# A change to a kernel

A Trainium2 kernel in raw Bass. Each change is traced through the code before it is run; then its result is given, and at the end why.

## The inputs

From the reference program:

~~~python
D_MODEL = 1024
BATCH = 1
SEQ = 512
DEPTH = 1
D_MIX = D_MODEL
DIFF_WIDTH = D_MIX // 2
DIFF_HEADS = 4
DIFF_QK_DIM = 64
DIFF_V_DIM = DIFF_WIDTH // DIFF_HEADS
NSA_WIDTH = D_MIX - DIFF_WIDTH
NSA_HEADS = 8
NSA_HEAD_DIM = NSA_WIDTH // NSA_HEADS
NSA_KV_HEADS = 2
NSA_GROUP = NSA_HEADS // NSA_KV_HEADS
CMP_BLOCK = 32
CMP_STRIDE = 16
CMP_HIDDEN = 256
SEL_BLOCK = 64
SEL_TOPK = 8
N_LOCAL_BLOCKS = 2
FORCE_BONUS = 1000.0
WINDOW = 512
Q_BLOCK = 128
SEL_Q_BLOCK = 32
RMS_EPS = 1e-6
NEG_BIG = -1e30
COL_DIFF_Q = DIFF_HEADS * 2 * DIFF_QK_DIM
COL_DIFF_K = DIFF_HEADS * 2 * DIFF_QK_DIM
COL_DIFF_V = DIFF_WIDTH
COL_DIFF_Z = DIFF_WIDTH
COL_NSA_Q = NSA_WIDTH
COL_NSA_KV = 6 * NSA_KV_HEADS * NSA_HEAD_DIM
COL_NSA_Z = NSA_WIDTH
COL_NSA_GATE = 3 * NSA_HEADS
IN_COLS = COL_DIFF_Q + COL_DIFF_K + COL_DIFF_V + COL_DIFF_Z + COL_NSA_Q + COL_NSA_KV + COL_NSA_Z + COL_NSA_GATE
D_CONV = 512
CONV_K = 3
N_HEADS = 8
HEAD_DIM = 64
D_ATTN = N_HEADS * HEAD_DIM
N_IDX_HEADS = 8
def setup_inputs(seed=0):
    out = dict(first_inputs(seed))
    for name, value in second_inputs(seed + 1).items():
        if name != "x":
            out[name + "_2"] = value
    return out
def setup_inputs(seed=0):
    import zlib
    import numpy as np
    out = dict(_drawn_inputs(seed))
    spreads = {}
    factors = {'norm_g': 2.673,
     'diff_q_norm_g': 4.71,
     'diff_k_norm_g': 5.756,
     'diff_lambda_q1': 34.09,
     'diff_lambda_k2': 3.112,
     'diff_subln_g': 4.824,
     'nsa_q_norm_g': 8.0,
     'nsa_k_norm_g': 8.0,
     'cmp_pos': 3.667,
     'cmp_b1': 8.0,
     'g_mix_2': 2.696,
     'b_gate_2': 8.0,
     'g_ffn_2': 11.792,
     'g_final_2': 7.745,
     'rel_bias_2': 3.434}
    for name, (base, spread) in spreads.items():
        noise = np.random.default_rng([zlib.crc32(name.encode()), seed]).standard_normal(out[name].shape)
        drawn = base * np.exp(spread * noise) if base else spread * noise
        out[name] = __import__('jax').numpy.asarray(drawn.astype(out[name].dtype))
    for name, factor in factors.items():
        out[name] = (out[name] * factor).astype(out[name].dtype)
    return out
~~~

## The kernel

This version passes the check below. Parts that the changes do not touch are left out, as marked.

~~~python
import math
from collections import Counter
from contextlib import ExitStack
import concourse.bass as bass
import numpy as np
from concourse import mybir
P = 128
T = 512
D = 1024
NT = T // P
ND = D // P
DH = 64
DIFF_HEADS = 4
NSA_HEADS = 8
KVH = 2
GROUP = NSA_HEADS // KVH
CMP_BLOCK, CMP_STRIDE, CMP_HIDDEN = 32, 16, 256
NCMP = (T - CMP_BLOCK) // CMP_STRIDE + 1
# ... lines 19 to 21 left out
DSA_HEADS = 8
# ... lines 23 to 26 left out
LRING = 7
PRING = 3
LAG = 3
PIECE = 512
# ... lines 31 to 42 left out
K_IDENT, K_ONES, K_MASK, K_CMASK, K_CVALID, K_STEP, K_END = 0, 128, 256, 768, 896, 1024, 1032
def shape_constants():
# ... lines 45 to 61 left out
    onehot = ((np.arange(BUCKETS)[:, None] == bucket[None, :]) & ((n >= 0) & (n < T))[None, :]).astype(np.float32)
    return const, distance, onehot
class Tile:
    def __init__(self, c0, m, kind, idx):
        self.c0, self.m, self.kind, self.idx = c0, m, kind, idx
class Unit:
    def __init__(self, name, parts, nk, width, tiles, k0=0, first=True, last=True, act=False, token=False):
# ... lines 69 to 76 stand in the diff
    def rows_of(w, r0, nk, c0, width):
        return w[r0 * P:(r0 + nk) * P, c0:c0 + width].rearrange("(k p) n -> p k n", p=P)
    w1in, w2in = a["w_in"][0], a["w_in_2"][0]
# ... lines 80 to 82 left out
    def token_units(name, w, c0, kind, half, ktiles=ND, act=False):
# ... lines 84 to 88 left out
        return [Unit(name, [(rows_of(w, s, end - s, c0, 512), 0, 512)], end - s, 512, tiles, k0=s, first=s == 0,
                     last=end == ktiles, act=act, token=True)
# ... lines 91 to 95 left out
    dq_u, dk_u, nq_u, nz_u, z_u = ([feature_unit(name, w1in, c0, kind, j) for j in range(2)] for name, c0, kind in (
# ... lines 97 to 124 left out
    left = {b: [] for b in range(8)}
# ... lines 126 to 136 left out
        waits, left[b] = left[b], None
# ... lines 138 to 183 left out
        elif t.kind in AUX_COPY:
# ... lines 185 to 187 left out
        elif t.kind in ("cmp", "kik", "z", "nz"):
# ... lines 189 to 201 left out
        elif t.kind in ("branch_a", "branch_b"):
# ... lines 203 to 240 left out
    def project(us, banks, size, before=None):
        for u in us:
            started = False
            for j, t in enumerate(u.tiles):
                if u.first:
                    t.bank, t.waits = take(banks)
                for k in range(0, u.nk, size):
                    if before is not None:
                        before()
                    if not started and next_of[u.n] is not None:
                        emit("split", u=next_of[u.n], of=u)
                        if next_of[u.n].lo_by == "lo_dve":
                            for o in range(0, ND * 256, PIECE):
                                later(1 + o // PIECE, lambda nxt=next_of[u.n], o=o: emit("low_piece", u=nxt, o=o))
                    started = True
                    ks = range(k, min(k + size, u.nk))
                    end = ks[-1] == u.nk - 1
                    t.done = upto("tile_done") if end and u.last else None
                    unit_end = end and j == len(u.tiles) - 1
                    part = upto("part_done") if unit_end and not u.last else None
                    if unit_end:
                        u.used = ("part_done", part) if part else ("tile_done", t.done)
                    emit("matmuls", u=u, t=t, j=j, ks=ks, end=end, part=part, fresh=fresh[0])
                    if end and u.last:
                        evacuated(t)
                        if t.kind == "branch_b" and t.idx < 4:
                            split_source("merged", t.idx, "DVE")
                    tick()
            if u.last:
                follow(u)
                fresh[0] = None
# ... lines 272 to 279 left out
    def transposed_norm(gain, banks):
        ts = []
        for k in range(ND):
# ... lines 283 to 287 left out
            h_lo_at[gain, k] = ("h_lo_done", upto("h_lo_done"))
            left[t.bank] = [h_lo_at[gain, k]]
            ts.append(t)
# ... lines 291 to 301 stand in the diff
        for j in jobs[which]:
            j.n, j.r, j.t, j.pair = job_n, sub_n, t_n, pair_n
            j.nt = 1 if which == "diff" else 2
            job_n += 1
            sub_n += 0 if j.compressed else 2
# ... lines 307 to 312 left out
    def attend(which, n=1):
        for _ in range(n):
            k = step_at[which]
            if k < steps_left[which]:
                enter = None
                if which != "diff" and k == LAG:
# ... lines 319 to 325 stand in the diff
    for i in range(NT):
        emit("row", nth=0, half=1, i=i, res=0)
    left[COL_BANK] = [("col_done", 1)]
# ... lines 329 to 335 left out
        col_waits, left[COL_BANK] = left[COL_BANK], [("col_done", 2)]
# ... lines 337 to 343 left out
    RING4, RING2 = (0, 1, 2, 3), (0, 1)
# ... lines 345 to 347 left out
        t.bank, t.waits = 6, left[6] + left[7]
        for half in range(2):
# ... lines 350 to 359 left out
        left[7] = [("kc_done", 1)]
# ... lines 361 to 368 left out
        left[6] = [("kc_squares", 2)]
# ... lines 370 to 372 left out
        left[6] = left[7] = [("cmp_lg_done", b + 1)]
# ... lines 374 to 377 left out
    project(nq_u + [ng_u], RING4, 4)
    later(5, lambda: scores(0))
    later(9, lambda: scores(1))
    project([nk_u] + dv_u, RING4, 4)
# ... lines 382 to 388 stand in the diff
        done = [0]
        def before():
            done[0] += 1
            while step_at[which] * pieces < done[0] * steps:
                attend(which)
        return before
# ... lines 395 to 401 stand in the diff
        t = Tile(0, P, "heads", h)
        t.bank, t.waits = take(RING2)
        t.done = upto("tile_done")
        t.ve = upto("mix_done")
        left[t.bank] = [("mix_done", t.ve)]
# ... lines 407 to 419 left out
    last = jobs["nsa"][-1]
    left[4] = left[5] = [("lg_done", last.r + 2)]
    left[3] = left[6] = [("pt_done", last.t + 2)]
    left[2] = left[7] = [("o_out", NSA_HEADS // 2)]
# ... lines 424 to 432 left out
    left[4] = left[5] = left[6] = left[7] = None
    at_index = [0]
    def index():
        for _ in range(2):
            if at_index[0] < 3 * DSA_HEADS // 2:
                emit("index", m=at_index[0])
                at_index[0] += 1
        if at_index[0] == 3 * DSA_HEADS // 2:
            at_index[0] += 1
            emit("select")
    project(q_u, RING4, 4, index)
    project(cb_u + cc_u + cx_u, RING4, 4)
    pieces = [0]
    def among_gates():
        n = pieces[0]
# ... lines 448 to 454 stand in the diff
    attend("dsa", steps_left["dsa"])
    left[3] = left[6] = [("pt_done", t_n)]
    left[2] = left[7] = [("o_out", (NSA_HEADS + DSA_HEADS) // 2)]
    left[4] = left[5] = [("lg_done", sub_n)]
# ... lines 459 to 471 left out
    ffn_at = dict(tile=count["tile_done"], n=ffn_u[0].n, waits=[left[b] for b in range(4)])
# ... lines 473 to 476 left out
    left[0], left[1] = [("gsilu", NFF - 1)], [("gsilu", NFF)]
    left[2], left[3] = [("act_done", NFF - 1)], [("act_done", NFF)]
# ... lines 479 to 486 left out
    with ctx:
        def sb(name, shape, dt=F32):
            return ctx.enter_context(nc.sbuf_tensor(name, shape, dt))
# ... lines 490 to 497 left out
        w_hi = sb("w_hi", [P, 2, 2048], F32R)
        w_lo = sb("w_lo", [P, 2, 2048], F32R)
        h_hi = sb("h_hi", [P, ND, T], F32R)
        h_lo = sb("h_lo", [P, ND, T], F32R)
        xres = sb("xres", [P, NT, D])
        zs = sb("zs", [P, NT, D])
# ... lines 504 to 510 stand in the diff
        vc = sb("vc", [P, KVH, DH])
        ngt = sb("ngt", [P, NT, 24])
        vec_rows = PT[0:NROWS, 0, 0:P]
        onehot = PT[:, :, :].rearrange("p a n -> p (a n)")[0:BUCKETS, P:P + BIASW]
        bias_row = L[0:DSA_HEADS, 4:6, :].rearrange("p a n -> p (a n)")
        ident = const[:, K_IDENT:K_IDENT + P]
# ... lines 517 to 529 left out
        dq, dk, nq, dv, kd = (region(2048 * j, 4, T) for j in range(5))
        vd = region(10240, 2, NT, P)
        oacc = region(11264, NT, 512)
        causal_distance = region(13312, T)
# ... lines 534 to 544 left out
        junk_rows = region(14848, 2 * P)
        q2, k2, v2 = region(0, 4, T), region(2048, T), region(2560, NT, DH)
        pm = region(2816, 1280)
        bh = region(4096, DSA_HEADS, T)
# ... lines 549 to 561 left out
        def causal_window(i):
            return slice(T - P - P * i, T)
        def work_of(i):
            o = {1: 0, 2: 256, 3: 640}[i]
            return work[:, o:o + P * (i + 1)]
        def pm_of(i):
            o = P * (i * (i + 1) // 2)
# ... lines 569 to 586 stand in the diff
        raw_in = [sem("raw_in0"), sem("raw_in1")]
        hi_done, lo_done, part_done, tile_done = sem("hi_done"), sem("lo_done"), sem("part_done"), sem("tile_done")
        lo_dve = sem("lo_dve")
        sc_evac, ve_evac, res_done, branch_done = sem("sc_evac"), sem("ve_evac"), sem("res_done"), sem("branch_done")
        col_tr, col_done, setup_done, eps_done = sem("col_tr"), sem("col_done"), sem("setup_done"), sem("eps_done")
        lam_dot, lam_exp, zero_done = sem("lam_dot"), sem("lam_exp"), sem("zero_done")
# ... lines 593 to 597 left out
        s_done, lg_done, ex_done, p_done, coef_done = sem("s_done"), sem("lg_done"), sem("ex_done"), sem("p_done"), sem("coef_done")
        scale_done, tr_done, pt_done, pv_done = sem("scale_done"), sem("tr_done"), sem("pt_done"), sem("pv_done")
        diff_evac, o_out, mix_done = sem("diff_evac"), sem("o_out"), sem("mix_done")
# ... lines 601 to 603 left out
        diff_sums, diff_root, diff_recip, diff_out = sem("diff_sums"), sem("diff_root"), sem("diff_recip"), sem("diff_out")
# ... lines 605 to 629 left out
            return i + 1 if nth == 0 else NT + 2 * NT * (nth - 1) + NT * half + i + 1
        def normed_at(nth, i):
            return (NT + 1) * nth + i + 1
# ... lines 633 to 642 stand in the diff
                return nq[rows, job.g, toks], kd[rows, 2 * job.br + (job.g // 2 != c), 0:n]
            return q2[rows, job.g, toks], k2[rows, 0:n]
        block = ctx.enter_context(nc.Block())
        @block.sync
        def _(sp):
            def load(u):
                if u.n >= 2:
                    wait_free(sp, [(order[u.n - 2].lo_by, order[u.n - 2].lo_end)])
                if u.n == 0:
                    src, half = u.parts[0][0], u.nk // 2
                    sp.dma_start(slot(raw, 0, u)[:, 0:half, :], src[:, 0:half, :]).then_inc(w0_in, 16)
                    sp.dma_start(slot(raw, 0, u)[:, half:u.nk, :], src[:, half:u.nk, :]).then_inc(raw_in[0], 16)
                    return
                for src, c0, width in u.parts:
                    sp.dma_start(slot(raw, u.n, u)[:, :, c0:c0 + width], src).then_inc(raw_in[u.n % 2], 16)
            def small_loads():
                rows = [(R_MIX, a["g_mix_2"][0].rearrange("(r c) -> r c", c=P)),
# ... lines 660 to 666 left out
                def small(dst, src):
                    nonlocal n_small
                    sp.dma_start(dst, src).then_inc(small_in, 16)
# ... lines 670 to 672 left out
                for half in range(2):
                    cols = slice(DH * half, DH * half + DH)
# ... lines 675 to 689 left out
            for u in units_before_ffn:
# ... lines 691 to 697 left out
                if 1 <= u.n < 5:
                    kv, half = divmod(u.n - 1, 2)
                    w1 = a["cmp_w1"][0, kv].rearrange("(q p) n -> p q n", p=P)
                    sp.dma_start(cmp_w1[kv][half], w1[:, 8 * half:8 * half + 8, :]).then_inc(w1_in[u.n - 1], 16)
# ... lines 702 to 711 left out
            sp.dma_start(gfin, a["g_final_2"].to_broadcast([P, D])).then_inc(gfin_in, 16)
# ... lines 713 to 715 left out
            for half in range(2):
                cols = slice(512 * half, 512 * half + 512)
                sp.wait_ge(y_done, NT + half)
                sp.dma_start(out[0, T - P:T, cols], zs[:, NT - 1, cols]).then_inc(out_done, 16)
            sp.wait_ge(out_done, 16 * (NT + 1))
        @block.gpsimd
        def _(pool_e):
            def split_lo(u):
                size = u.nk * u.width
                for o in range(0, size, PIECE):
                    pool_e.wait_ge(hi_done, u.hi0 + o // PIECE + 1 if u.n == 0 else u.hi_end)
                    if u.n == 0 and o == 0:
                        pool_e.wait_ge(xn_done, NT + 1)
                    cols = slice(o, min(o + PIECE, size))
# ... lines 730 to 741 stand in the diff
                pool_e.wait_ge(recip_done, t.recip)
                pool_e.wait_ge(ve_evac, t.ve)
                r = scratch(t)
                x = dests[t.kind][:, t.idx, :]
                nc.gpsimd.tensor_tensor(kd[:, 2 * t.idx, :] if t.kind == "kd" else x, x, r, ALU.mult).then_inc(norm_done, 1)
            nc.gpsimd.memset(vc[:, :, :], 0.0).then_inc(zero_done, 1)
            split_lo(order[0])
            for kind, e in plan:
                if kind == "split" and e["u"].lo_by == "lo_done":
# ... lines 751 to 756 stand in the diff
                if kind == "attend" and e["which"] != "diff":
                    k = e["k"] - 1
                    if 0 <= k < len(jobs[e["which"]]) and not jobs[e["which"]][k].compressed:
                        scale(jobs[e["which"]][k])
# ... lines 761 to 765 left out
                if kind == "attended" and e["which"] == "nsa":
                    last = jobs["nsa"][-1]
                    pool_e.wait_ge(scratch_in, 16)
                    pool_e.wait_ge(s_done, last.r + 2)
                    pool_e.wait_ge(pv_done, last.n + 1)
                    pool_e.dma_start(bh, bass.AP(bias_dram.tensor, 0, [[1, P], [BIASW, DSA_HEADS], [1, T]]))\
                          .then_inc(bias_in, 16)
                if kind == "ffn":
                    n0 = e["n"]
                    def ffn_lo(n, value):
                        pool_e.wait_ge(hi_done, value)
                        for o in range(0, ND * 256, PIECE):
                            cols = slice(o, o + PIECE)
                            nc.gpsimd.tensor_tensor(w_lo[:, n % 2, cols], raw[:, n % 2, cols],
                                                    w_hi[:, n % 2, cols].bitcast(F32), ALU.subtract).then_inc(lo_done, 1)
# ... lines 781 to 784 left out
        def _(sc):
            act_fn = nc.scalar.activation
            def split_first(o):
                sc.wait_ge(raw_in[0] if o >= ND * 128 else w0_in, 16)
                act_fn(w_hi[:, 0, o:o + PIECE], raw[:, 0, o:o + PIECE], ACT.Copy).then_inc(hi_done, 1)
# ... lines 790 to 802 left out
            def evacuate(t):
# ... lines 804 to 831 left out
                if kind == "iq":
                    act_fn(iq[:, idx, :], src, ACT.Copy).then_inc(sc_evac, 1)
                if kind == "q2":
                    act_fn(q2[:, idx, :], src, ACT.Copy, scale=-(DH ** -0.5)).then_inc(sc_evac, 1)
                if kind in ("cb", "cc", "cx"):
                    dst = dict(cb=ya, cc=cc, cx=cx)[kind][:, idx, :]
                    act_fn(dst, src, ACT.Copy).then_inc(sc_evac, 1)
                if kind == "gate":
                    if idx == 0:
                        sc.wait_ge(ix_acc, 3 * DSA_HEADS)
# ... lines 842 to 845 left out
            def root(t):
                sc.wait_ge(aux_done, t.aux)
                act_fn(scratch(t), bank[t.aux_bank][:, :], ACT.Sqrt, bias=eps).then_inc(aux_root, 1)
            def row(nth, half, i, res):
# ... lines 850 to 860 left out
                act_fn(zs[:, i, part], xres[:, i, part], ACT.Square, accum_out=st[:, o:o + 1]).then_inc(squares, 1)
                if half:
# ... lines 863 to 865 left out
                    act_fn(st[:, ST_RS + i:ST_RS + i + 1], st[:, o:o + 1], ACT.Sqrt, scale=1.0 / D,
                           bias=st[:, ST_BASE + i:ST_BASE + i + 1] if nth > 0 else eps).then_inc(roots, 1)
            def attend(which, k):
# ... lines 869 to 881 stand in the diff
                        if t >= PRING:
                            sc.wait_ge(pv_done, t_end[t - PRING])
                        src = bank[T_BANKS[c]]
# ... lines 885 to 896 stand in the diff
                    act_fn(kc[:, :], bank[KEY_BANK][:, 0:2 * NCMP], ACT.Square).then_inc(kc_squares, 1)
                if part == 1:
                    sc.wait_ge(kc_avg, 1)
                    act_fn(kc[:, :], bank[KEY_BANK][:, P:P + 2 * NCMP], ACT.Sqrt, bias=eps).then_inc(kc_root, 1)
            def split_source_hi(what, m):
# ... lines 902 to 914 left out
                act_fn(h_hi[:, m, :], split_sources[what][m], ACT.Copy).then_inc(h_hi_done, 1)
            for kind, e in plan:
# ... lines 917 to 926 left out
                if kind == "transpose_norm":
                    if e["nth"] == 0:
                        sc.wait_ge(col_done, 1)
                    for t in e["tiles"]:
# ... lines 931 to 933 left out
                        act_fn(h_hi[:, t.idx, :], bank[t.bank][:, :], ACT.Copy,
                               scale=col[:, e["gain"] + t.idx:e["gain"] + t.idx + 1]).then_inc(h_hi_done, 1)
# ... lines 936 to 988 left out
        def _(ve):
            v = nc.vector
            count_ = [0]
            def chain(ins):
                ins.then_inc(dve_step, 1)
                count_[0] += 1
                ve.wait_ge(dve_step, count_[0])
            def spread(x, *dims):
                return bass.AP(x.tensor, x.offset, [list(x.ap[0])] + [list(d) for d in dims])
# ... lines 998 to 1019 left out
            def evacuate(t):
# ... lines 1021 to 1059 left out
                if kind == "branch_a":
# ... lines 1061 to 1063 left out
                    v.scalar_tensor_tensor(gate(idx), gate(idx), 1.0, src[:, :], ALU.add, ALU.mult).then_inc(branch_done, 1)
                if kind == "branch_b":
                    ve.wait_ge(tile_done, t.done)
                    chain(v.scalar_tensor_tensor(gate(8 + idx), gate(8 + idx), 1.0, src[:, :], ALU.add, ALU.mult))
                    v.tensor_tensor(gate(idx), gate(idx), gate(8 + idx), ALU.add).then_inc(branch_done, 1)
            def finish(t):
                if t.kind in NORM:
# ... lines 1071 to 1073 left out
                    if t.kind == "kd":
                        ve.wait_ge(recip_done, t.recip)
                        for kv in range(KVH):
                            rows, from_ = slice(DH * (1 - kv), DH * (1 - kv) + DH), slice(DH * kv, DH * kv + DH)
                            ins = v.tensor_tensor(kd[rows, 2 * t.idx + 1, :], kda[from_, t.idx, :], r[from_, :], ALU.mult)
                        ins.then_inc(kd_done, 1)
                    return
                blocks = bank[t.aux_bank][:, :].rearrange("p (i c) -> p i c", c=P)
                ve.wait_ge(aux_done, t.aux)
                if t.kind == "vd":
                    v.tensor_copy(vd[:, t.idx, :, :], blocks).then_inc(aux_copied, 1)
                elif t.kind == "ng":
                    v.tensor_scalar(ngt[:, :, :], blocks[:, :, 96:120], 0.25, 0.25, ALU.mult, ALU.add).then_inc(aux_copied, 1)
# ... lines 1087 to 1090 left out
            def convolve(m):
# ... lines 1092 to 1095 left out
                chain(v.tensor_tensor(u_, u_, y_, ALU.mult))
                chain(v.tensor_scalar(y_, u_, w[2], None, ALU.mult))
                chain(v.scalar_tensor_tensor(y_[:, 1:T], u_[:, 0:T - 1], w[1], y_[:, 1:T], ALU.mult, ALU.add))
# ... lines 1099 to 1150 stand in the diff
                if job.which == "nsa":
                    z = mix(4 + job.g)
                    ve.wait_ge(ve_evac, nz_u[job.g // 2].tiles[job.g % 2].ve)
# ... lines 1154 to 1161 stand in the diff
                    ve.wait_ge(scratch_in, 16)
                    ve.wait_ge(norm_done, nk_u.tiles[1].normed)
                if k == 0 and which == "dsa":
                    ve.wait_ge(topk_done, 1)
                    ve.wait_ge(bias_in, 16)
                if k < len(js) and not js[k].compressed:
# ... lines 1168 to 1173 left out
            def compressed(b, part):
                cmn, csm = st[:, ST_CMN:ST_CMN + 16], st[:, ST_CSM:ST_CSM + 16]
                l3 = pc[:, b, :].rearrange("p (j c) -> p j c", c=32)[:, :, 0:NCMP]
                if part == 1:
                    ve.wait_ge(cmp_s_done, 2 * b + 2)
                    for hh in range(GROUP):
                        ins = v.scalar_tensor_tensor(
# ... lines 1181 to 1185 left out
                    v.tensor_tensor(l3, l3, spread(cmn[:, 0:1], [1, 16], [0, NCMP]), ALU.subtract).then_inc(cmp_lg_done, 1)
                if part == 3:
# ... lines 1188 to 1194 left out
                    v.tensor_tensor(l3, l3, spread(csm[:, 0:1], [1, 16], [0, NCMP]), ALU.mult).then_inc(cmp_p_done, 1)
# ... lines 1196 to 1321 left out
        def _(pe):
            mm = nc.tensor.matmul
            def matmuls(u, t, j, ks, end, part, fresh):
# ... lines 1325 to 1330 left out
                for k in ks:
                    if j == 0:
                        wait_free(pe, [(u.lo_by, u.lo0 + ((k + 1) * u.width - 1) // PIECE + 1)])
# ... lines 1334 to 1337 left out
                    if u.token:
                        cols = slice(P * j, P * j + P)
                        operands_ = [(x[:, h, cols], w[:, k, :]) for x, w in ((h_hi, hi), (h_lo, hi), (h_hi, lo))]
                    else:
                        cols = slice(t.c0, t.c0 + t.m)
                        operands_ = [(w[:, k, cols], x[:, h, :]) for w, x in ((hi, h_hi), (hi, h_lo), (lo, h_hi))]
                    for p, (stationary, moving) in enumerate(operands_):
                        if fresh is not None and j == 0 and p < 2:
                            wait_free(pe, [(h_hi_at, h_lo_at)[p][fresh, u.k0 + k]])
                        ins = mm(bank[t.bank][0:t.m, :], stationary, moving, start=s and p == 0, stop=e and p == 2,
                                 skip_group_check=u.token)
# ... lines 1349 to 1352 left out
            def aux(t):
# ... lines 1354 to 1357 left out
                dst = bank[t.aux_bank]
                if t.kind in NORM:
                    mm(dst[:, :], ones, scratch(t), start=True, stop=True).then_inc(aux_done, 1)
                else:
                    for i in range(NT):
                        ins = nc.tensor.transpose(dst[:, P * i:P * i + t.m], scratch(t)[:, P * i:P * i + P],
                                                  ident[0:t.m, 0:t.m])
                    ins.then_inc(aux_done, 1)
            def score(job):
                for c in range(2):
# ... lines 1368 to 1382 stand in the diff
                for c in range(job.nt):
                    t = job.t + c
                    if enter is not None and job.which != "diff":
                        pe.wait_ge(pt_done, job.t)
                    elif t >= job.nt:
                        pe.wait_ge(pt_done, t - job.nt + 1)
                    dst = bank[T_BANKS[c]]
                    if job.compressed:
                        h = 2 * job.g + c
                        pe.wait_ge(cmp_p_done, h // GROUP + 1)
                        for j in range(NT):
                            o = P * (h % GROUP) + 32 * j
                            ins = nc.tensor.transpose(dst[0:NCMP, P * j:P * j + P], pc[:, h // GROUP, o:o + NCMP], ident)
                    else:
                        if job.which == "diff":
# ... lines 1398 to 1420 stand in the diff
                    if job.g == 0:
                        pe.wait_ge(aux_copied, nv_u.tiles[1].copied)
# ... lines 1423 to 1441 stand in the diff
                if which == "dsa" and k == 0:
                    pe.wait_ge(ix_relu, 3 * DSA_HEADS)
# ... lines 1444 to 1446 left out
                if which == "diff" and k == 0:
# ... lines 1448 to 1454 left out
            def hidden(t, half):
                kv = t.idx
                if half == 0:
                    wait_free(pe, t.waits)
                    pe.wait_ge(flat_done, 2 * kv + 2)
                pe.wait_ge(w1_in[2 * kv + half], 32 if kv == 0 and half == 0 else 16)
# ... lines 1461 to 1596 left out
def kernel(**inputs):
# ... lines 1598 to 1603 left out
    ins = {name: nc.dram_tensor(f"in_{name}", x.shape, mybir.dt.from_np(x.dtype), kind="ExternalInput").ap()
# ... lines 1605 to 1609 left out
~~~

## The check

Each version is built for the chip and then run in the instruction-level simulator with its race detector on. The run must end, and the outputs must be finite and agree with the reference within bounds. A version can fail by a data race, a semaphore race, a deadlock, NaN or inf, wrong values, a read of memory that it has not written, or a refusal by the build. The simulator fills memory that was never written with NaN and refuses most reads of bytes that still belong to an earlier tile.

## Change 1, to the kernel above

~~~diff
--- before.py
+++ after.py
@@ -69,8 +69,19 @@
         self.name, self.parts, self.nk, self.width, self.tiles = name, parts, nk, width, tiles
         self.k0, self.first, self.last, self.act, self.token = k0, first, last, act, token
 class Job:
-    def __init__(self, which, g, i, br=0, compressed=False):
-        self.which, self.g, self.i, self.br, self.compressed = which, g, i, br, compressed
+    def __init__(self, which, g, blocks, br=0, compressed=False):
+        self.which, self.g, self.blocks, self.br, self.compressed = which, g, blocks, br, compressed
+    def offset(self, i):
+        return sum(P * (b + 1) for b in self.blocks if b < i)
+    @property
+    def width(self):
+        return sum(P * (b + 1) for b in self.blocks)
+    @property
+    def first(self):
+        return self.blocks[0] == 0
+    @property
+    def last(self):
+        return self.blocks[-1] == NT - 1
 def build(nc, a, out):
     F32, F32R = mybir.dt.float32, mybir.dt.float32r
     ACT, ALU, AX = mybir.ActivationFunctionType, mybir.AluOpType, mybir.AxisListType
@@ -291,11 +302,12 @@
         emit("transpose_norm", gain=gain, nth=norms_so_far[0], tiles=ts)
         norms_so_far[0] += 1
         fresh[0] = gain
-    jobs = dict(diff=[Job("diff", h, i) for h in range(DIFF_HEADS) for i in range(NT)], nsa=[], dsa=[])
+    STEPS = ((0, 1), (2,), (3,))
+    jobs = dict(diff=[Job("diff", h, blocks) for h in range(DIFF_HEADS) for blocks in STEPS], nsa=[], dsa=[])
     for g in range(NSA_HEADS // 2):
-        jobs["nsa"].append(Job("nsa", g, NT - 1, compressed=True))
-        jobs["nsa"] += [Job("nsa", g, i, br) for br in range(2) for i in range(NT)]
-    jobs["dsa"] = [Job("dsa", g, i) for g in range(DSA_HEADS // 2) for i in range(NT)]
+        jobs["nsa"].append(Job("nsa", g, (NT - 1,), compressed=True))
+        jobs["nsa"] += [Job("nsa", g, blocks, br) for br in range(2) for blocks in STEPS]
+    jobs["dsa"] = [Job("dsa", g, blocks) for g in range(DSA_HEADS // 2) for blocks in STEPS]
     sub_n = t_n = job_n = pair_n = 0
     t_end = []
     for which in ("diff", "nsa", "dsa"):
@@ -319,7 +331,7 @@
                     enter, left[3] = left[3], None
                 if which != "diff" and k == LAG + 1:
                     enter, left[7] = left[7], None
-                if which == "nsa" and k == 9 + LAG + 1 or which == "dsa" and k == NT + LAG + 1:
+                if which != "diff" and k == len(jobs[which]) // 4 + LAG + 1:
                     enter, left[2] = left[2], None
                 emit("attend", which=which, k=k, enter=enter)
                 step_at[which] += 1
@@ -382,7 +394,7 @@
     flush()
     diff_enter = left[3] + left[4] + left[5] + left[6] + left[7]
     left[4], left[5], left[6] = None, None, None
-    left[3] = left[7] = [("diff_evac", DIFF_HEADS * NT)]
+    left[3] = left[7] = [("diff_evac", len(jobs["diff"]))]
     AUXB[0] = (2,)
     turn[RING2] = 0
     def ahead(which, steps, pieces):
@@ -395,7 +407,7 @@
     project([nv_u] + nz_u[:1], RING2, 2, ahead("diff", steps_left["diff"], 16))
     for m in range(6):
         later(2 * m + 1, lambda m=m: emit("diff_norm", m=m))
-    project(nz_u[1:] + z_u, RING2, 2, ahead("nsa", 33, 24))
+    project(nz_u[1:] + z_u, RING2, 2, ahead("nsa", 26, 24))
     flush()
     last_of_block = count["tile_done"]
     def heads_out(h):
@@ -448,7 +460,7 @@
         pieces[0] += 1
         if n < 4:
             emit("convolve", m=n)
-        if n >= 8:
+        if n >= 12:
             attend("dsa")
     project(gate_u[:2], RING4, 4, among_gates)
     project(gate_u[2:], RING2, 4, among_gates)
@@ -504,7 +516,7 @@
         pool = sb("pool", [P, 16384])
         L = sb("L", [P, LRING, T])
         PT = sb("PT", [P, PRING, T])
-        st = sb("st", [P, 256])
+        st = sb("st", [P, 304])
         hid = sb("hid", [P, 2, 2, 2 * NCMP])
         kc = sb("kc", [P, 2 * NCMP])
         kc_t = sb("kc_t", [P, 2 * NCMP])
@@ -569,18 +581,22 @@
             return pm[:, o:o + P * (i + 1)]
         bank = [ctx.enter_context(nc.psum_tensor(f"bank{j}", [P, T], F32)) for j in range(8)]
         S_BANKS, T_BANKS, O_BANKS, DIFF_O, KEY_BANK, VALUE_BANK, CMP_BANKS = (4, 5), (6, 3), (7, 2), (7, 3), 7, 6, (6, 7)
-        ST_MN, ST_SM, ST_RS, ST_EPS, ST_NEGLAM, ST_SS, ST_RR, ST_LAM = 0, 16, 64, 80, 81, 84, 92, 96
+        ST_MN, ST_SM, ST_RS, ST_EPS, ST_NEGLAM, ST_SS, ST_RR, ST_LAM = 0, 32, 64, 80, 81, 84, 92, 96
         ST_SS2, ST_BASE = 224, 228
-        ST_CMN, ST_CSM, ST_TOP, ST_DSS, ST_C2, ST_DC, ST_GNQ, ST_GDQ = 100, 116, 132, 160, 192, 208, 216, 220
+        ST_CMN, ST_CSM, ST_TOP, ST_DSS, ST_C2, ST_DC, ST_GNQ, ST_GDQ = 100, 116, 132, 160, 256, 288, 216, 220
         eps = st[:, ST_EPS:ST_EPS + 1]
         neglam = st[:, ST_NEGLAM:ST_NEGLAM + 1]
         def stats(base, job):
-            o = base + 2 * (job.n % 8)
-            return st[:, o:o + 2]
-        def stat(base, job, c):
-            return stats(base, job)[:, c:c + 1]
-        def diff_coef(job):
-            return st[:, ST_DC + job.n % 8:ST_DC + job.n % 8 + 1]
+            o = base + 4 * (job.n % 8)
+            return st[:, o:o + 2 * len(job.blocks)]
+        def stat(base, job, c, i):
+            o = 2 * job.blocks.index(i) + c
+            return stats(base, job)[:, o:o + 1]
+        def diff_coef(job, i):
+            o = ST_DC + 2 * (job.n % 8) + job.blocks.index(i)
+            return st[:, o:o + 1]
+        def columns(job, i):
+            return slice(job.offset(i), job.offset(i) + P * (i + 1))
         const_in, w0_in = sem("const_in"), sem("w0_in")
         first_in, small_in, w1_in = sem("first_in"), sem("small_in"), [sem(f"w1_in{j}") for j in range(4)]
         x_in = [sem(f"x_in{i}") for i in range(NT)]
@@ -633,10 +649,10 @@
         gains = dict(dq=lambda idx: st[:, ST_GDQ + idx:ST_GDQ + idx + 1], dk=lambda idx: col[:, R_GDK:R_GDK + 1],
                      nq=lambda idx: st[:, ST_GNQ + idx:ST_GNQ + idx + 1], kd=lambda idx: col[:, R_GKS + idx:R_GKS + idx + 1])
         dests = dict(dq=dq, dk=dk, nq=nq, kd=kda)
-        def operands(job, c):
+        def operands(job, c, i):
             rows = slice(DH * c, DH * c + DH)
-            toks = slice(P * job.i, P * job.i + P)
-            n = P * (job.i + 1)
+            toks = slice(P * i, P * i + P)
+            n = P * (i + 1)
             if job.which == "diff":
                 return dq[rows, job.g, toks], dk[rows, job.g, 0:n]
             if job.which == "nsa":
@@ -730,12 +746,12 @@
                     nc.gpsimd.tensor_tensor(w_lo[:, u.n % 2, cols], raw[:, u.n % 2, cols],
                                             w_hi[:, u.n % 2, cols].bitcast(F32), ALU.subtract).then_inc(lo_done, 1)
             def scale(job):
-                n = P * (job.i + 1)
                 pool_e.wait_ge(coef_done, job.pair + 1)
                 for c in range(2):
-                    x = L[:, (job.r + c) % LRING, 0:n]
-                    nc.gpsimd.tensor_tensor(x, x, stat(ST_C2, job, c).to_broadcast([P, n]), ALU.mult)\
-                        .then_inc(scale_done, 1)
+                    for i in job.blocks:
+                        x = L[:, (job.r + c) % LRING, columns(job, i)]
+                        ins = nc.gpsimd.tensor_tensor(x, x, stat(ST_C2, job, c, i).to_broadcast([P, P * (i + 1)]), ALU.mult)
+                    ins.then_inc(scale_done, 1)
             def finish(t):
                 if t.kind not in NORM:
                     return
@@ -751,6 +767,7 @@
                     split_lo(e["u"])
                 if kind == "small_arrays":
                     pool_e.wait_ge(rows_done, 2)
+                    nc.gpsimd.memset(PT[:, 0:2, 3 * P:T], 0.0).then_inc(zero_done, 1)
                     pool_e.dma_start(bias_dram, bias_row[:, 0:BIASW]).then_inc(scratch_in, 16)
                 if kind == "finish":
                     finish(e["t"])
@@ -869,13 +886,16 @@
                 js = jobs[which]
                 if which == "diff" and 0 <= k - LAG - 2 < len(js):
                     job = js[k - LAG - 2]
-                    cols = slice(P * job.i, P * job.i + P)
                     sc.wait_ge(pv_done, job.n + 1)
-                    act_fn(oacc[:, job.i, P * job.g:P * job.g + P], bank[DIFF_O[job.n % 2]][:, cols], ACT.Copy,
-                           scale=stat(ST_C2, job, 0)).then_inc(diff_evac, 1)
+                    for i in job.blocks:
+                        ins = act_fn(oacc[:, i, P * job.g:P * job.g + P], bank[DIFF_O[job.n % 2]][:, P * i:P * i + P], ACT.Copy,
+                                     scale=stat(ST_C2, job, 0, i))
+                    ins.then_inc(diff_evac, 1)
                 if 0 <= k - LAG < len(js):
                     job = js[k - LAG]
-                    w, rows = P * (job.i + 1), NCMP if job.compressed else P
+                    w, rows = job.width, NCMP if job.compressed else P
+                    if job.compressed:
+                        sc.wait_ge(zero_done, 2)
                     for c in range(job.nt):
                         t = job.t + c
                         sc.wait_ge(tr_done, t + 1)
@@ -885,12 +905,13 @@
                         act_fn(PT[0:rows, t % PRING, 0:w], src[0:rows, 0:w], ACT.Copy).then_inc(pt_done, 1)
                 if k < len(js) and not js[k].compressed:
                     job = js[k]
-                    n = P * (job.i + 1)
                     for c in range(2):
-                        x = L[:, (job.r + c) % LRING, 0:n]
                         sc.wait_ge(lg_done, job.r + c + 1)
-                        act_fn(x, x, ACT.Exp, scale=-1.0, bias=stat(ST_MN, job, c), accum_out=stat(ST_SM, job, c))\
-                            .then_inc(ex_done, 1)
+                        for i in job.blocks:
+                            x = L[:, (job.r + c) % LRING, columns(job, i)]
+                            ins = act_fn(x, x, ACT.Exp, scale=-1.0, bias=stat(ST_MN, job, c, i),
+                                         accum_out=stat(ST_SM, job, c, i))
+                        ins.then_inc(ex_done, 1)
             def keys(part):
                 if part == 0:
                     sc.wait_ge(kc_mm, 1)
@@ -1099,52 +1120,61 @@
                 chain(v.scalar_tensor_tensor(y_[:, 2:T], u_[:, 0:T - 2], w[0], y_[:, 2:T], ALU.mult, ALU.add))
                 v.tensor_tensor(ya[:, m, :], ya[:, m, :], y_, ALU.mult).then_inc(conv_done, 1)
             def logits(job):
-                i, n = job.i, P * (job.i + 1)
                 for c in range(2):
                     r = job.r + c
                     ve.wait_ge(s_done, r + 1)
                     if r >= LRING:
                         before = sub_job[r - LRING]
                         ve.wait_ge(tr_done, before.t + (1 if before.nt == 1 else r - LRING - before.r + 1))
-                    x = L[:, r % LRING, 0:n]
-                    src, bias = bank[S_BANKS[c]][:, 0:n], causal_distance[:, causal_window(i)]
-                    factor = 1.0
-                    if job.which == "diff":
-                        factor = 4.0 ** -(job.g + 1)
-                    elif job.which == "nsa":
-                        factor = 2.0 ** -(2 * job.g + c + 1)
-                    else:
-                        chain(v.tensor_tensor(x, src, spread(bh[:, 2 * job.g + c, n - 1:n], [-1, n]), ALU.add))
-                        src, bias = x, pm_of(i)
-                    v.tensor_tensor_reduce(out=x, in0=src, in1=bias, scale=factor, scalar=3e38, op0=ALU.add, op1=ALU.min,
-                                           accum_out=stat(ST_MN, job, c)).then_inc(lg_done, 1)
+                    for i in job.blocks:
+                        n = P * (i + 1)
+                        x = L[:, r % LRING, columns(job, i)]
+                        src, bias = bank[S_BANKS[c]][:, columns(job, i)], causal_distance[:, causal_window(i)]
+                        factor = 1.0
+                        if job.which == "diff":
+                            factor = 4.0 ** -(job.g + 1)
+                        elif job.which == "nsa":
+                            factor = 2.0 ** -(2 * job.g + c + 1)
+                        else:
+                            chain(v.tensor_tensor(x, src, spread(bh[:, 2 * job.g + c, n - 1:n], [-1, n]), ALU.add))
+                            src, bias = x, pm_of(i)
+                        ins = v.tensor_tensor_reduce(out=x, in0=src, in1=bias, scale=factor, scalar=3e38, op0=ALU.add,
+                                                     op1=ALU.min, accum_out=stat(ST_MN, job, c, i))
+                    ins.then_inc(lg_done, 1)
             def coefficient(job):
-                r, n = job.r, P * (job.i + 1)
+                r = job.r
                 ve.wait_ge(ex_done, r + 2)
                 rc = stats(ST_C2, job)
                 if job.which == "diff":
-                    c = diff_coef(job)
                     chain(v.reciprocal(rc, stats(ST_SM, job)))
-                    chain(v.tensor_scalar(c, rc[:, 1:2], stat(ST_SM, job, 0), neglam, ALU.mult, ALU.mult))
-                    v.scalar_tensor_tensor(L[:, r % LRING, 0:n], L[:, (r + 1) % LRING, 0:n], c, L[:, r % LRING, 0:n],
-                                           ALU.mult, ALU.add).then_inc(p_done, 1)
+                    for i in job.blocks:
+                        chain(v.tensor_scalar(diff_coef(job, i), stat(ST_C2, job, 1, i), stat(ST_SM, job, 0, i), neglam,
+                                              ALU.mult, ALU.mult))
+                        x = columns(job, i)
+                        ins = v.scalar_tensor_tensor(L[:, r % LRING, x], L[:, (r + 1) % LRING, x], diff_coef(job, i),
+                                                     L[:, r % LRING, x], ALU.mult, ALU.add)
+                    ins.then_inc(p_done, 1)
                 elif job.which == "nsa":
-                    g = 8 * (1 + job.br) + 2 * job.g
+                    g, i = 8 * (1 + job.br) + 2 * job.g, job.blocks[0]
                     chain(v.reciprocal(rc, stats(ST_SM, job)))
-                    v.tensor_tensor(rc, rc, ngt[:, job.i, g:g + 2], ALU.mult).then_inc(coef_done, 1)
+                    pairs = [[2, len(job.blocks)], [1, 2]]
+                    v.tensor_tensor(spread(rc[:, 0:1], *pairs), spread(rc[:, 0:1], *pairs),
+                                    spread(ngt[:, i, g:g + 1], [24, len(job.blocks)], [1, 2]), ALU.mult).then_inc(coef_done, 1)
                 else:
                     v.reciprocal(rc, stats(ST_SM, job)).then_inc(coef_done, 1)
             def outputs(job):
                 if job.which == "diff":
-                    x = oacc[:, job.i, P * job.g:P * job.g + P]
                     ve.wait_ge(diff_evac, job.n + 1)
-                    if job.n >= 2:
-                        ve.wait_ge(diff_sums, job.n - 1)
-                    o = ST_DSS + 4 * job.i + job.g
-                    v.tensor_tensor_reduce(out=dq_junk(job), in0=x, in1=x, scale=1.0, scalar=0.0, op0=ALU.mult, op1=ALU.add,
-                                           accum_out=st[:, o:o + 1]).then_inc(diff_sums, 1)
+                    for i in job.blocks:
+                        x = oacc[:, i, P * job.g:P * job.g + P]
+                        n = NT * job.g + i
+                        if n >= 2:
+                            ve.wait_ge(diff_sums, n - 1)
+                        o = ST_DSS + 4 * i + job.g
+                        v.tensor_tensor_reduce(out=dq_junk(n), in0=x, in1=x, scale=1.0, scalar=0.0, op0=ALU.mult, op1=ALU.add,
+                                               accum_out=st[:, o:o + 1]).then_inc(diff_sums, 1)
                     return
-                if job.compressed or (job.which == "nsa" and job.br == 0) or job.i < NT - 1:
+                if job.compressed or (job.which == "nsa" and job.br == 0) or not job.last:
                     return
                 O = bank[O_BANKS[job.g % 2]]
                 ve.wait_ge(pv_done, job.n + 1)
@@ -1154,8 +1184,8 @@
                     v.tensor_tensor(z, O[:, :], z, ALU.mult).then_inc(o_out, 1)
                 else:
                     v.tensor_copy(ot2[:, job.g, :], O[:, :]).then_inc(o_out, 1)
-            def dq_junk(job):
-                return junk_rows[:, P * (job.n % 2):P * (job.n % 2) + P]
+            def dq_junk(n):
+                return junk_rows[:, P * (n % 2):P * (n % 2) + P]
             def attend(which, k):
                 js = jobs[which]
                 if k == 0 and which == "diff":
@@ -1368,15 +1398,17 @@
                     r = job.r + c
                     if r >= 2:
                         pe.wait_ge(lg_done, r - 1)
-                if job.which == "diff" and job.i == 0:
+                if job.which == "diff" and job.first:
                     pe.wait_ge(norm_done, max(u.tiles[job.g % 2].normed for u in (dq_u[job.g // 2], dk_u[job.g // 2])))
-                if job.which == "nsa" and job.i == 0:
+                if job.which == "nsa" and job.first:
                     pe.wait_ge(kd_done, 2)
                     pe.wait_ge(norm_done, max(nk_u.tiles[1].normed, nq_u[job.g // 2].tiles[job.g % 2].normed))
-                n = P * (job.i + 1)
-                for c in range(2):
-                    q, k = operands(job, c)
-                    mm(bank[S_BANKS[c]][:, 0:n], q, k, start=True, stop=True).then_inc(s_done, 1)
+                for i in job.blocks:
+                    for c in range(2):
+                        q, k = operands(job, c, i)
+                        ins = mm(bank[S_BANKS[c]][:, columns(job, i)], q, k, start=True, stop=True)
+                        if i == job.blocks[-1]:
+                            ins.then_inc(s_done, 1)
             def transpose(job, enter):
                 if enter is not None:
                     wait_free(pe, enter)
@@ -1398,23 +1430,24 @@
                             pe.wait_ge(p_done, job.n + 1)
                         else:
                             pe.wait_ge(scale_done, 2 * job.pair + c + 1)
-                        for j in range(job.i + 1):
-                            ins = nc.tensor.transpose(dst[:, P * j:P * j + P], L[:, (job.r + c) % LRING, P * j:P * j + P], ident)
+                        for o in range(0, job.width, P):
+                            ins = nc.tensor.transpose(dst[:, o:o + P], L[:, (job.r + c) % LRING, o:o + P], ident)
                     ins.then_inc(tr_done, 1)
             def values(job, enter):
-                O, i = bank[DIFF_O[job.n % 2] if job.which == "diff" else O_BANKS[job.g % 2]], job.i
+                O = bank[DIFF_O[job.n % 2] if job.which == "diff" else O_BANKS[job.g % 2]]
                 if enter is not None:
                     wait_free(pe, enter)
-                cols = slice(P * i, P * i + P)
                 pe.wait_ge(pt_done, job.t + job.nt)
                 if job.which == "diff":
                     if job.n > 1:
                         pe.wait_ge(diff_evac, job.n - 1)
                     if job.n == 0:
                         pe.wait_ge(sc_evac, dv_u[1].tiles[-1].sc)
-                    for j in range(i + 1):
-                        ins = mm(O[:, cols], PT[:, job.t % PRING, P * j:P * j + P], dv[:, j, P * job.g:P * job.g + P],
-                                 start=j == 0, stop=j == i)
+                    for i in job.blocks:
+                        for j in range(i + 1):
+                            o = job.offset(i) + P * j
+                            ins = mm(O[:, P * i:P * i + P], PT[:, job.t % PRING, o:o + P], dv[:, j, P * job.g:P * job.g + P],
+                                     start=j == 0, stop=j == i)
                     ins.then_inc(pv_done, 1)
                     return
                 if job.compressed:
@@ -1423,19 +1456,21 @@
                         pe.wait_ge(kc_squares, 2)
                     elif job.g >= 2:
                         pe.wait_ge(o_out, job.g - 1)
-                if job.which == "dsa" and job.i == 0 and job.g >= 2:
+                if job.which == "dsa" and job.first and job.g >= 2:
                     pe.wait_ge(o_out, NSA_HEADS // 2 + job.g - 1)
                 dsa = job.which == "dsa"
-                for j in range(1 if job.compressed else i + 1):
+                if job.compressed:
                     for half in range(2):
-                        rows, pt = slice(DH * half, DH * half + DH), PT[:, (job.t + half) % PRING, :]
-                        if job.compressed:
-                            ins = mm(O[rows, :], vc[:, job.g // 2, :], pt, start=True, stop=False, skip_group_check=True)
-                        else:
-                            kv = DH * (job.g // 2)
-                            x = v2[:, j, :] if dsa else vd[:, job.br, j, kv:kv + DH]
-                            ins = mm(O[rows, cols], x, pt[:, P * j:P * j + P], start=dsa and j == 0,
-                                     stop=j == i and (dsa or job.br == 1), skip_group_check=True)
+                        ins = mm(O[DH * half:DH * half + DH, :], vc[:, job.g // 2, :], PT[:, (job.t + half) % PRING, :],
+                                 start=True, stop=False, skip_group_check=True)
+                else:
+                    kv = DH * (job.g // 2)
+                    for i in job.blocks:
+                        for j in range(i + 1):
+                            o, x = job.offset(i) + P * j, v2[:, j, :] if dsa else vd[:, job.br, j, kv:kv + DH]
+                            for half in range(2):
+                                ins = mm(O[DH * half:DH * half + DH, P * i:P * i + P], x, PT[:, (job.t + half) % PRING, o:o + P],
+                                         start=dsa and j == 0, stop=j == i and (dsa or job.br == 1), skip_group_check=True)
                 ins.then_inc(pv_done, 1)
             def attend(which, k, enter):
                 js = jobs[which]
~~~

### Trace

1. The diff in order.
 - `Job` takes `blocks`; adds `offset`, `width`, `first`, `last`.
 - `STEPS = ((0, 1), (2,), (3,))`: three jobs per head pass instead of four.
 - The entry to bank 2 is `len(jobs[which]) // 4 + LAG + 1`.
 - `left[3]`, `left[7]` wait `diff_evac` at `len(jobs["diff"])`.
 - `ahead("nsa", 26, 24)`; dsa starts at `n >= 12`.
 - `st` grows 256 to 304; `ST_SM`, `ST_C2`, `ST_DC` move; helpers take `i`.
 - `operands` takes `i`; Pool `scale`: per-block columns of L.
 - Pool: `memset(PT[:, 0:2, 3 * P:T], 0.0)` raises `zero_done`.
 - ACT: diff evacuation, PT copy width, `zero_done` wait, exp per block.
 - DVE: `logits`, `coefficient`, `outputs`, `dq_junk`.
 - PE: `score`, `transpose`, `values`.

2. Job layout. Blocks (0,1): block 0 at columns 0:128, block 1 at 128:384, width 384. (2,) is 0:384 and (3,) is 0:512. All fit one 512-column bank and one L or PT slot. Compressed uses (NT-1,), width 512, `first` False. Diff has 12 jobs, nsa 4·(1+6) = 28, dsa 12.

3. Entry to bank 2. For nsa 28 // 4 = 7, and job 7 is the compressed job of g=1, the first user of `O_BANKS[1]` = 2; the old 9 named the same place. For dsa 12 // 4 = 3, the first job of g=1. `values` runs at the step whose offset is LAG+1, matching the old constants. This closes.

4. Counts. Does `diff_evac` still match? ACT now does `ins.then_inc(diff_evac, 1)` once per job, so 12 at the end; `outputs` waits `job.n + 1` and `values` waits `job.n - 1`. Consistent. `diff_sums` still rises per block: n = NT*g+i takes 0..15 in order, 16 increments, so an unseen waiter for 16 would keep its value. Junk slot n%2 is guarded by `diff_sums >= n - 1`, which covers n-2.

5. Schedule. Attention steps number jobs plus a constant; nsa had 33 of its steps in the ahead phase, now 26 with 8 fewer jobs, leaving about the same tail. Lines 407 to 419 are left out; the remainder is presumably drained there. For dsa the first two gate units use RING4, which owns banks 2 and 3. If each unit has two tiles of two pieces, that is pieces 0..7; dsa's k=3 takes `left[3]` at n = 15 and k=7 takes `left[2]` at n = 19, later than before (11 and 16). What is not done is drained by `attend("dsa", steps_left["dsa"])`. No ring bank is taken after being set to None by this change.

6. `st` columns. MN 0..31, SM 32..63, RS 64.., DSS 160..191, GNQ 216, GDQ 220, SS2 224, BASE 228, C2 256+32 = 288, DC 288+16 = 304. Listed names start at or beyond 64 apart from MN and SM, and DC ends exactly at 304. Growth is 192 bytes per partition. The printed tensors are large: the seven known or implied 16 KiB tensors, pool 64 KiB, L 14 KiB, PT 6 KiB. Lines 490 to 497 hide some allocations, so the total cannot be formed; nothing printed shows the limit crossed.

7. PT zeroing, why and whether complete. The compressed copy writes `PT[0:rows, ...]` with rows = NCMP = 31, while `values` reads all 128 partitions of 512 columns against zero rows of `vc`. NaN in those rows would poison the product. Diff t = 0..11 and slot = t%3: (0,1) goes to slot 0 with 384 columns, (2,) to slot 1 with 384, (3,) to slot 2 with 512. So the diff jobs leave 384:512 of slots 0 and 1 unwritten, exactly the columns of the memset. The first compressed job has t = 12, 13, slots 0 and 1. The next has t = 26, 27, slots 2 and 0, all finite. Complete.

8. Does the memset race with aliases in PT? `onehot` is flat columns 128 to 128+BIASW, about 767, so slot 0 columns 384:512 hold onehot. The memset comes after `pool_e.wait_ge(rows_done, 2)`, the same wait that lets the DMA read all of `bias_row[:, 0:BIASW]`. That row is the product made from onehot; its being complete means the matmuls reading onehot are complete. `vec_rows` is columns 0:128, untouched. Closed by the `rows_done` wait.

9. Later accessors of that region. Diff copies to slots 0 and 1 stop at 384, disjoint. The compressed copy does `sc.wait_ge(zero_done, 2)` first. PE reads after `pt_done`, raised by ACT after that wait, so the order is transitive. `zero_done` goes 1 (vc) then 2, both from Pool. A wait for 1 could only be met by the vc memset first, since the second memset is behind it in each core's own order. GpSimd SBUF memset is legal.

10. `score`. Loop is i outer, c inner: block 0 c0, block 0 c1, block 1 c0 with increment, block 1 c1 with increment. The Trainium skill's TensorE page states matmuls start and complete in program order, so `s_done >= r+1` covers both blocks of bank 4. Could the second `start=True` harm block 0? The PSUM page says it clears bits over the bank, not data; block 0 is a complete one-matmul group. Both `lg_done` waits precede every write. Closed.

11. `logits`. Each block reads its columns, with `causal_window(i)` or `pm_of(i)`, and its own MN column 2*idx+c. The dsa path chains before the reduce reads x. `lg_done` sits on the last reduce; VectorE is strict FIFO, and the unchanged `kd_done` loop uses the same form. The slot guard `tr_done` stays before the loop.

12. exp and `coefficient`. ACT writes SM per block, disjoint columns, increment on the last. Diff: `reciprocal` chained over 4 values, then coefficient = (1/SM1)·SM0·neglam chained, then L0 += c·L1 over `columns(job, i)`; the final scale is C2 of c=0, which is 1/SM0. Algebra holds. nsa: out and in0 are `[2, len], [1, 2]` over rc, in1 is `[24, len], [1, 2]` from ngt, whose row is 24 wide; block 1 lies 24 after block 0. Largest g+1 is 23. Reciprocal is chained before it.

13. `scale`. For each c, all blocks, one increment: 2 per pair, matching `2 * job.pair + c + 1`. Each core finishes its share of one instruction before the next, so the last completion covers the earlier block; the inputs come through `coef_done`, not from another Pool core.

14. `transpose` and copy. o = 0, 128, 256 for (0,1); ACT copies 0:384. `values` reads offset(i)+P*j: 0, 128, 256, the right pairs. In diff, groups run to completion block by block in one bank; evacuation waits `pv_done`, and job n+2 waits `diff_evac`.

15. nsa and dsa `values`. Compressed starts the bank, both branches accumulate with start False on the same columns, stop for br 1. dsa: starting block 1 clears bits after block 0 is finished, data kept; block 1's j=1 adds to bits set by its own j=0. `job.first` and `job.last` replace i == 0 and i == NT-1 correctly.

16. Ring of statistics: slot 4*(n%8), no overlap between unequal widths. Reuse eight jobs later comes after `tr_done` of a later job than n, whose transpose needed C2's readers. Closed.

17. Weighing: the riskiest access is the PT memset over onehot; `rows_done >= 2` before it and `zero_done >= 2` after it close it. What remains is unseen lines (an allocation total, a hidden use of `job.i`). The forecast is a pass.

Verdict before the run: it passes the check (chance of passing: 86 in 100).

### Result

The version passed the check. It also gave the right result on a Trainium2 chip.

## Why change 1 passed

A near version read memory that it had not written, or went out of bounds:

~~~text
RuntimeError: Attempt to read data for sbuf tensor PT (id: 20) accessed memory that's partially uninitialized
~~~

From that version to this one:

~~~diff
--- before.py
+++ after.py
@@ -768,4 +768,5 @@
                 if kind == "small_arrays":
                     pool_e.wait_ge(rows_done, 2)
+                    nc.gpsimd.memset(PT[:, 0:2, 3 * P:T], 0.0).then_inc(zero_done, 1)
                     pool_e.dma_start(bias_dram, bias_row[:, 0:BIASW]).then_inc(scratch_in, 16)
                 if kind == "finish":
@@ -894,4 +895,6 @@
                     job = js[k - LAG]
                     w, rows = job.width, NCMP if job.compressed else P
+                    if job.compressed:
+                        sc.wait_ge(zero_done, 2)
                     for c in range(job.nt):
                         t = job.t + c
~~~

The new block schedule most easily breaks at `PT`. A compressed job copies only `PT[0:rows, t % PRING, 0:w]` with rows = `NCMP` = 31, but its matmul takes all 128 partitions and 512 columns of `PT[:, (job.t + half) % PRING, :]`.

Previously, full-width diff jobs at t = 3, 7, 11, 15 filled slots 0, 1, 2, 0. Now diff has 12 jobs: `(0, 1)` and `(2,)` write 384 columns into slots 0 and 1, and only `(3,)` fills slot 2. The first compressed job has t = 12, 13, so it reads slots 0 and 1, whose columns 384:512 no diff job wrote. `onehot` covers only rows `0:BUCKETS` of slot 0 there.

`nc.gpsimd.memset(PT[:, 0:2, 3 * P:T], 0.0)` writes exactly that gap. `sc.wait_ge(zero_done, 2)` puts the copy, and through `pt_done` the matmul, after it.

The near version lacks these lines, and its message calls `PT` "partially uninitialized". The reader is likely this matmul; the message names no instruction. The rule is the message's and the code's: every byte a plain matmul's operand covers must be written, although the extra rows meet zeros in `vc`. The separate chip result covers this version; no chip run of the near version is shown.

The trace in hindsight. The forecast was right. Step 7 decided it: recounting gives t = 12, 13 in slots 0 and 1, then 26, 27 in slots 2 and 0, and the uncovered columns 384:512 match the memset. Step 9 supplied the ordering.

Step 16 is too short for diff: ACT also reads C2 in the evacuation, after the transpose; `diff_evac` and ACT's queue order cover that reader.

Step 8 rested on left-out lines for what raises `rows_done`; step 5 assumed tile and piece counts and the nsa drain; step 6 formed no space total. The build and the simulator run settle the space total and show no race or deadlock over those lines in the simulator.

To carry over. When a new schedule narrows the writes into ring slots, recompute which slot each later full-width reader meets, and check that every row and column it covers was written and ordered before it, even where the other operand is zero.
